# A change to a kernel

A Trainium2 kernel in Tile. Each change is traced through the code before it is run; then its result is given, and at the end why.

## The inputs

From the reference program:

~~~python
D_MODEL = 1024
BATCH = 1
SEQ = 256
DEPTH = 2
CTX_LEN = 256
GRID_W = 64
HEAD_DIM = 64
ROPE_BASE = 10000.0
Q_BLOCK = 128
EPS = 1e-6
N_MOD = 9
N_BRANCH = 4
BRANCH_W = D_MODEL // 2
A_Q_HEADS = BRANCH_W // HEAD_DIM
A_KV_HEADS = 2
A_GROUP = A_Q_HEADS // A_KV_HEADS
B_CH = BRANCH_W
CONV_W = 31
C_HEADS = BRANCH_W // (2 * HEAD_DIM)
C_V_DIM = 2 * HEAD_DIM
D_GROUPS = 4
D_GROUP_CH = BRANCH_W // D_GROUPS
D_FF = 256 * ((8 * D_MODEL // 3 + 255) // 256)
ATTN_SCALE = HEAD_DIM ** -0.5
IN_SIZES = (A_Q_HEADS * HEAD_DIM, A_KV_HEADS * HEAD_DIM, A_KV_HEADS * HEAD_DIM,
            2 * B_CH,
            C_HEADS * 2 * HEAD_DIM, C_HEADS * 2 * HEAD_DIM, C_HEADS * C_V_DIM,
            D_GROUPS * D_GROUP_CH,
            N_BRANCH * D_MODEL)
IN_COLS = sum(IN_SIZES)
kernel_name = 'hybrid_prefix_dit_block'
_drawn_inputs = setup_inputs
def setup_inputs(seed: int = 0) -> dict:
    key = jax.random.key(seed)
    ks = jax.random.split(key, 21)
    def nrm(k, shape, scale):
        return jax.random.normal(k, shape, jnp.float32) * scale
    return {
        'x': nrm(ks[0], (BATCH, SEQ, D_MODEL), 1.0),
        'c': nrm(ks[1], (BATCH, D_MODEL), 1.0),
        'ctx': nrm(ks[2], (BATCH, CTX_LEN, D_MODEL), 1.0),
        'c_ctx': nrm(ks[3], (D_MODEL,), 1.0),
        'ada_w': nrm(ks[4], (DEPTH, D_MODEL, N_MOD * D_MODEL), 0.5 * D_MODEL ** -0.5),
        'ada_b': nrm(ks[5], (DEPTH, N_MOD * D_MODEL), 0.01),
        'norm_g': 1.0 + nrm(ks[6], (DEPTH, 3, D_MODEL), 0.02),
        'ffn_w1': nrm(ks[7], (DEPTH, 2, D_MODEL, D_FF), D_MODEL ** -0.5),
        'ffn_w3': nrm(ks[8], (DEPTH, 2, D_MODEL, D_FF), D_MODEL ** -0.5),
        'ffn_w2': nrm(ks[9], (DEPTH, 2, D_FF, D_MODEL), D_FF ** -0.5),
        'w_in': nrm(ks[10], (DEPTH, D_MODEL, IN_COLS), D_MODEL ** -0.5),
        'qk_norm_a': 1.0 + nrm(ks[11], (DEPTH, 2, HEAD_DIM), 0.02),
        'conv_w': nrm(ks[12], (DEPTH, CONV_W, B_CH), CONV_W ** -0.5),
        'conv_b': nrm(ks[13], (DEPTH, B_CH), 0.01),
        'conv_ln_g': 1.0 + nrm(ks[14], (DEPTH, B_CH), 0.02),
        'conv_ln_b': nrm(ks[15], (DEPTH, B_CH), 0.01),
        'diff_lam': nrm(ks[16], (DEPTH, 4, HEAD_DIM), 0.1),
        'diff_subln_g': 1.0 + nrm(ks[17], (DEPTH, C_V_DIM), 0.02),
        'w_branch': nrm(ks[18], (DEPTH, N_BRANCH, BRANCH_W, D_MODEL), BRANCH_W ** -0.5),
        'w_out': nrm(ks[19], (DEPTH, D_MODEL, D_MODEL), D_MODEL ** -0.5),
        'final_g': 1.0 + nrm(ks[20], (D_MODEL,), 0.02),
    }
def setup_inputs(seed=0):
    import zlib
    import numpy as np
    out = dict(_drawn_inputs(seed))
    spreads = {}
    factors = {'ada_b': 3.831,
     'norm_g': 6.366,
     'qk_norm_a': 8.0,
     'conv_b': 30.493,
     'conv_ln_g': 31.728,
     'conv_ln_b': 60.013,
     'diff_lam': 3.535,
     'diff_subln_g': 27.154,
     'final_g': 8.793}
    for name, (base, spread) in spreads.items():
        noise = np.random.default_rng([zlib.crc32(name.encode()), seed]).standard_normal(out[name].shape)
        drawn = base * np.exp(spread * noise) if base else spread * noise
        out[name] = jnp.asarray(drawn.astype(out[name].dtype))
    for name, factor in factors.items():
        out[name] = (out[name] * factor).astype(out[name].dtype)
    return out
~~~

## The kernel

This version passes the check below. Parts that the changes do not touch are left out, as marked.

~~~python
import math
from contextlib import ExitStack, nullcontext
import numpy as np
import concourse.bacc as bacc
import concourse.bass as bass
import concourse.tile as tile
from concourse import mybir
from concourse.bass_utils import run_bass_kernel_spmd
F32 = mybir.dt.float32
F32R = mybir.dt.float32r
AF = mybir.ActivationFunctionType
ALU = mybir.AluOpType
AX = mybir.AxisListType
E = mybir.EngineType
PSUM = bass.MemoryType.PSUM
L, D, FF = 2, 1024, 2816
DB, FB = D // 128, FF // 128
T = 256
EPS = 1e-6
A_Q, A_K, A_V, B_A, B_G, C_Q, C_K, C_V, D_U, GATE = (
    0, 512, 640, 768, 1280, 1792, 2304, 2816, 3328, 3840)
TAPS = 31
PAD = 15
LAT, CTX, ALL = slice(0, T), slice(T, 2 * T), slice(0, 2 * T)
N_CHUNKS = L * ((2 * 3 * DB * FB + DB * 62 + 16 * DB + 64) // 8 + 72)
def a_cols(j):
    return np.concatenate([np.arange(64 * j, 64 * j + 64), np.arange(256 + 64 * j, 256 + 64 * j + 64)])
SMALL = {}
# ... lines 29 to 36 left out
N_SMALL = _at + 24
CONSTS = {}
# ... lines 39 to 43 left out
N_CONST = _at
EARLY = CONSTS["cos"][0]
def constants():
    out = np.zeros((128, N_CONST), np.float32)
    def put(name, a):
        o, w = CONSTS[name]
        out[:, o:o + w] = a
# ... lines 51 to 55 left out
    ang = np.tile(np.concatenate([row, row, col, col], axis=1).T, (2, 1))
# ... lines 57 to 70 left out
def lambda_init(l):
    return 0.8 - 0.6 * math.exp(-0.3 * l)
def spread(main, *sides):
    total, at = sum(c for c, _ in main), 0.0
    done = [0] * len(sides)
    for c, step in main:
        step()
        at += c
        for i, side in enumerate(sides):
            upto = min(len(side), int(len(side) * at / total + 1e-6))
            for f in side[done[i]:upto]:
                f()
            done[i] = upto
def stepped(steps, costs):
    return [(c, lambda: next(steps)) for c in costs]
class Chunk:
    def __init__(self, hi, lo):
        self.hi, self.lo = hi, lo
    def __getitem__(self, k):
        return self.hi[:, k], self.lo[:, k]
    def wide(self, k):
        return tuple(t[:, k:k + 4].rearrange("p a b -> p (a b)") for t in (self.hi, self.lo))
class Build:
    def __init__(self, nc, tc, es, d):
        self.nc, self.tc, self.d = nc, tc, d
        self.order = []
        self.after = self.region = None
        pool = lambda name, **kw: es.enter_context(tc.tile_pool(name=name, **kw))
# ... lines 99 to 104 left out
        self.small = f.tile([128, N_SMALL], F32, name="small")
        self.const = f.tile([128, EARLY], F32, name="const")
        self.h = f.tile([128, DB, 2 * T], F32, name="h")
        self.nh = f.tile([128, DB, 2 * T], F32R, name="nh")
        self.nl = f.tile([128, DB, 2 * T], F32R, name="nl")
        self.st = f.tile([128, DB, 32], F32, name="st")
        self.mod = [f.tile([128, 72, 2], F32, name=f"mod{l}") for l in range(L)]
        self.lam = [f.tile([128, 4], F32, name=f"lam{l}") for l in range(L)]
        self.eps = f.tile([128, 1], F32, name="eps")
        self.zero = f.tile([128, 1], F32, name="zero")
    def sm(self, *key):
        o, w = SMALL[key if len(key) > 1 else key[0]]
        return self.small[:, o:o + w]
    def cst(self, name):
        o, w = CONSTS[name]
        return self.const[:, o:o + w] if o < EARLY else self.late[:, o - EARLY:o - EARLY + w]
    def temp(self, name, n=512):
        return self.tmp.tile([128, n], F32, tag="t", name=name, bufs=4)
    def held(self, name, n=512):
        return self.tmp.tile([128, n], F32, tag="held", name=name, bufs=2)
    def acc(self, name):
        return self.ps.tile([128, 512], F32, tag="acc", name=name, bufs=2)
    def pair(self, name):
        return self.ps.tile([128, 512], F32, tag="pair", name=name, bufs=2)
    def aux(self, name):
        return self.ps.tile([128, 512], F32, tag="aux", name=name, bufs=4)
    def raw(self, desc, pool=None, tag="raw", bufs=3, soon=True):
        i = len(self.order)
        self.order.append(desc)
        r = (pool or self.wp).tile([128, 1024], F32, tag=tag, name=f"{tag}{i}", bufs=bufs)
        with self.tc.high_priority() if soon else nullcontext():
            self.nc.sync.dma_start(out=r, in_=self.d["wst"][i])
        return r
    def cut(self, r, low="vector", pool=None, bufs=3, into=None):
        i = len(self.order)
        with self.tc.high_priority():
            if into is None:
                hi, lo = ((pool or self.wp).tile([128, 8, 128], F32R, tag=n, name=f"{n}{i}", bufs=bufs) for n in ("hi", "lo"))
            else:
                hi, lo = (into[:, c].rearrange("p (a b) -> p a b", a=8) for c in (0, 1))
            hv, lv = (t.rearrange("p a b -> p (a b)") for t in (hi, lo))
            self.nc.scalar.activation(out=hv, in_=r, func=AF.Copy)
            getattr(self.nc, low).tensor_tensor(out=lv, in0=r, in1=hv.bitcast(F32), op=ALU.subtract)
        return Chunk(hi, lo)
    def chunk(self, desc):
        return self.cut(self.raw(desc))
    def columns(self, name, idx, cols):
        return [(name, idx, np.arange(128 * k, 128 * k + 128), cols) for k in range(8)]
    def column(self, name, idx, cols):
        return self.chunk(self.columns(name, idx, cols))
    def mm3(self, out, w, x, start, stop):
        mm = self.nc.tensor.matmul
        mm(out, w[0], x[0], start=start, stop=False)
        mm(out, w[0], x[1], start=False, stop=False)
        mm(out, w[1], x[0], start=False, stop=stop)
    def split(self, hi, lo, src, scale=1.0):
        nc = self.nc
        nc.scalar.activation(out=hi, in_=src, func=AF.Copy, scale=scale)
        if scale == 1.0:
            nc.vector.tensor_tensor(out=lo, in0=src, in1=hi.bitcast(F32), op=ALU.subtract)
        else:
            nc.vector.scalar_tensor_tensor(out=lo, in0=src, scalar=scale, in1=hi.bitcast(F32), op0=ALU.mult,
                                           op1=ALU.subtract)
    def n(self, k, cols):
        return self.nh[:, k, cols], self.nl[:, k, cols]
    def start(self, pool):
# ... lines 171 to 176 left out
        first = [(f"p{n}_{i}", f"ffn_w{n}", i) for i in (0, 1) for n in (1, 3)]
        groups = [range(a, b) for a, b in ((0, 1), (1, 2), (2, 4), (4, 6), (6, 8))]
        loaded = (1, 2, 3, 4, 4)
        for gi, group in enumerate(groups):
# ... lines 181 to 186 left out
            raw.append(pool.tile([128, DB, 256 * n], F32, name=f"adaraw{gi}"))
# ... lines 188 to 198 left out
        for cols in (LAT, CTX):
            q = pool.tile([128, DB, T], F32, tag="q", name=f"q{cols.start}", bufs=1)
# ... lines 201 to 235 left out
        c = pool.tile([128, 2, D], F32, tag="q", name="condrow", bufs=1)
        nc.sync.dma_start(out=c, in_=d["cond"])
        nc.scalar.activation(out=c, in_=c, func=AF.Silu)
        self.cond = self.dram.tile([128, 2, D], F32, name="cond", tag="cond", bufs=1)
        nc.sync.dma_start(out=self.cond, in_=c)
    def ada(self, l, m, pool):
        nc = self.nc
        raw, st = [], {}
        def load(k):
            raw.append(self.raw([("ada_w", (l,), np.arange(128 * k, 128 * k + 128),
                                  (m * D + 32 * g + (np.arange(DB) * 128)[:, None] + np.arange(32)[None, :]).ravel())
                                 for g in range(4)], pool, "adaraw", DB - 1, False))
        def step(k):
            if k == 0:
                st["ps"] = self.aux(f"ada{l}{m}")
            for g in range(4):
                nc.tensor.matmul(st["ps"][32 * g:32 * g + 32, 0:256], self.st[:, k, :], raw[k][:, 256 * g:256 * g + 256],
                                 start=k == 0, stop=k == DB - 1)
            if k == 0:
                load(DB - 1)
        def end():
            t = self.temp(f"adat{l}{m}", 256)
            nc.vector.transpose(out=t, in_=st["ps"][:, 0:256])
            self.modulated(l, m, t.rearrange("p (b r) -> p b r", r=32)[:, :, 0:2])
        for k in range(DB - 1):
            load(k)
        return [lambda k=k: step(k) for k in range(DB)], end
    def ada_rows(self, l, ms, cond, products):
        nc = self.nc
        nc.sync.dma_start(out=cond, in_=self.cond)
        def step(m, b):
            r = self.raw([("ada_w.T", (l,), m * D + 128 * b + np.arange(128), np.arange(D))])
            for s in range(2):
                nc.vector.scalar_tensor_tensor(out=products[:, s], in0=r, scalar=1.0, in1=cond[:, s], op0=ALU.mult,
                                               op1=ALU.mult, accum_out=self.mod[l][:, m * DB + b, s:s + 1])
            if b == DB - 1:
                self.modulated(l, m, self.mod[l][:, m * DB:(m + 1) * DB, :])
        return [lambda m=m, b=b: step(m, b) for m in ms for b in range(DB)]
    def modulated(self, l, m, x, blocks=slice(0, DB)):
        nc = self.nc
        n = blocks.stop - blocks.start
        v = self.mod[l][:, m * DB + blocks.start:m * DB + blocks.stop, :]
        wide = lambda a: a[:, blocks].unsqueeze(2).broadcast_to([128, n, 2])
        nc.vector.tensor_tensor(out=v, in0=x, in1=wide(self.sm("ada_b", l)[:, m * DB:(m + 1) * DB]), op=ALU.add)
        if m in (1, 4, 7):
            nc.vector.scalar_tensor_tensor(out=v, in0=v, scalar=1.0,
                                           in1=wide(self.sm("norm_g", l)[:, (m // 3) * DB:(m // 3 + 1) * DB]),
                                           op0=ALU.add, op1=ALU.mult)
        elif m in (2, 8):
            nc.vector.tensor_scalar(out=v, in0=v, scalar1=0.5, scalar2=None, op0=ALU.mult)
    def square(self, b, cols):
        nc = self.nc
        n = cols.stop - cols.start
        if b == 0:
            if cols.start == 0:
                self.ssum = self.held("ssum")
            nc.scalar.activation(out=self.ssum[:, cols], in_=self.h[:, b, cols], func=AF.Square)
            return lambda: None
        s = self.aux(f"sq{b}")
        nc.scalar.activation(out=s[:, 0:n], in_=self.h[:, b, cols], func=AF.Square)
        return lambda: nc.vector.tensor_tensor(out=self.ssum[:, cols], in0=self.ssum[:, cols], in1=s[:, 0:n], op=ALU.add)
    def rstd(self, x, n, count, name, heads=1):
# ... lines 298 to 303 left out
        r = self.tmp.tile([128, 8], F32, tag="rs", name=f"{name}_s", bufs=2)
        nc.vector.tensor_reduce(out=r[:, 0:m], in_=ps[:, 0:n].rearrange("p (m f) -> p m f", m=m), axis=AX.X, op=ALU.add)
        nc.scalar.activation(out=r[:, 0:m], in_=r[:, 0:m], func=AF.Sqrt, scale=1.0 / count, bias=self.eps)
        nc.vector.reciprocal(out=r[:, 0:m], in_=r[:, 0:m])
        w = self.tmp.tile([128, 512], F32, tag="rstd", name=f"{name}_w", bufs=1)
        nc.vector.tensor_copy(out=w[:, 0:n].rearrange("p (m f) -> p m f", m=m),
                              in_=r[:, 0:m].unsqueeze(2).broadcast_to([128, m, n // m]))
        def turn(ps=ps):
            for i in range(nt):
                nc.tensor.transpose(ps[:, 128 * i:128 * i + 128], w[:, 128 * i:128 * i + 128], self.cst("ident"))
            return ps[:, 0:n]
        return turn
    def norm_parts(self, l, which, s, r, pooled=()):
# ... lines 317 to 320 left out
        def mods(b):
            i = 3 * which * DB + b
            return md[:, i + DB, s:s + 1], md[:, i, s:s + 1]
        def start(b):
            t[b] = self.temp(f"nt{b}", T)
            scale, shift = mods(b)
            if b in pooled:
                nc.vector.tensor_tensor(out=t[b], in0=self.h[:, b, cols], in1=r, op=ALU.mult)
                nc.gpsimd.tensor_scalar(out=t[b], in0=t[b], scalar1=scale, scalar2=shift, op0=ALU.mult, op1=ALU.add)
            else:
                nc.vector.scalar_tensor_tensor(out=t[b], in0=self.h[:, b, cols], scalar=scale, in1=r, op0=ALU.mult,
                                               op1=ALU.mult)
        def high(b):
            if b in pooled:
                nc.scalar.activation(out=self.nh[:, b, cols], in_=t[b], func=AF.Copy)
            else:
                nc.scalar.activation(out=self.nh[:, b, cols], in_=t[b], func=AF.Identity, bias=mods(b)[1])
        def low(b):
            hi, lo = self.nh[:, b, cols], self.nl[:, b, cols]
            if b in pooled:
                nc.gpsimd.tensor_tensor(out=lo, in0=t[b], in1=hi.bitcast(F32), op=ALU.subtract)
            else:
                nc.vector.scalar_tensor_tensor(out=lo, in0=t[b], scalar=mods(b)[1], in1=hi.bitcast(F32), op0=ALU.add,
                                               op1=ALU.subtract)
        return start, high, low
    def norm(self, l, which, s, r):
        pooled = (3, 6)
        start, high, low = self.norm_parts(l, which, s, r, pooled)
        def step(i):
            if i - 2 in pooled:
                low(i - 2)
            if i < DB:
                start(i)
            if 0 <= i - 1 < DB:
                high(i - 1)
            if i >= 2 and i - 2 not in pooled:
                low(i - 2)
        return [lambda i=i: step(i) for i in range(DB + 2)]
    def norm_rstd(self, l, which, s):
        return self.rstd(self.ssum[:, (LAT, CTX)[s]], T, D, f"n{l}{which}{s}")
    def park(self, cols):
        self.parked = self.dram.tile([DB, 128, 512], F32, name="parked", tag="parked", bufs=1)
        for b in range(DB):
            self.nc.sync.dma_start(out=self.parked[b, :, cols], in_=self.h[:, b, cols])
    def project(self, l, m, b, block, n, x, w, h0=None, warm=False):
        p = self.acc(f"pr{l}{m}{b}")
        for k in range(n):
            self.mm3(p[:, 0:w], block(b, k), [t[:, 0:w] for t in x(k)], k == 0, k == n - 1)
            if k == n - 1:
                self.epilogue(l, m, b, p, slice(0, w), h0)()
                if warm:
                    t = self.tmp.tile([128, 1], F32, tag="warm", name="warm", bufs=1)
                    self.nc.scalar.activation(out=t, in_=self.ssum[:, 0:1], func=AF.Sqrt)
            if k % 8 == 7 or k == n - 1:
                yield
    def epilogue(self, l, m, b, p, cols, h0=None):
        h = self.h[:, b]
        for s, c in enumerate((LAT, CTX)):
            if cols.start <= c.start < cols.stop:
                self.nc.vector.scalar_tensor_tensor(out=h[:, c], in0=p[:, c], scalar=self.mod[l][:, m * DB + b, s:s + 1],
                                                    in1=(h if h0 is None else h0)[:, c], op0=ALU.mult, op1=ALU.add)
        return self.square(b, cols)
    def close(self, l, m, last, block, n, x, w, h0s, closing, fill=(), fill_end=None, early=0):
        l2, which, first = closing
        two = lambda i: (self.acc, self.pair) if i < 2 else (self.aux, self.aux)
        banks = {b: [p(f"{n}{l}{m}{b}") for p, n in zip(two(i), ("pr", "prc"))] for i, b in enumerate(reversed(last))}
        def product(s, b, k):
            c = (LAT, CTX)[s]
            self.mm3(banks[b][s][:, c], block(b, k), [t[:, c] for t in x(k)], k == 0, k == n - 1)
# ... lines 390 to 394 left out
        for b, k in todo:
            block(b, k)
        raws = [self.raw(c) for c in first]
        self.region = self.tc.manual_schedule(engines={E.PE, E.DVE, E.Activation, E.Pool})
        self.region.__enter__()
        self.first = []
        split = lambda i, low="vector": self.first.append(self.cut(raws[i], low))
        for b, k in todo:
            product(0, b, k)
            if k == n - 1:
                self.epilogue(l, m, b, banks[b][0], LAT, h0s.get(b))()
                if w == T:
                    split(len(self.first), "gpsimd")
        beside = [lambda a=a: product(1, *a) for a in todo] if w > T else list(fill)
        for f in beside[:4]:
# ... lines 410 to 413 left out
        if w == T:
            split(2, "gpsimd")
        elif not early:
            split(0, "gpsimd")
        r = turn()
        for f in beside[8:]:
# ... lines 420 to 423 left out
            def end(b):
                adds[b] = self.epilogue(l, m, b, banks[b][1], CTX, h0s.get(b))
# ... lines 426 to 436 left out
        if not early:
            split(1)
        split(2, "gpsimd")
        self.after = self.context(l2, which)
    def context(self, l, which):
        turn = []
        def norm():
            for f in self.norm(l, which, 1, turn[0]()):
                f()
        return [lambda: turn.append(self.norm_rstd(l, which, 1)), norm]
    def halves(self, banks, widths):
        alone = not self.after
        for part in (LAT, CTX):
            todo = [(i, k) for i, n in enumerate(widths) if n >= part.stop for k in range(DB)]
            for i, k in sorted(todo, key=lambda x: x[1]) if alone else todo:
                self.mm3(banks[i][:, part], self.first[i][k], self.n(k, part), k == 0, k == DB - 1)
                if part is LAT and (i, k) in ((0, 7), (1, 2)) and self.after:
                    self.after.pop(0)()
        self.region.__exit__(None, None, None)
    def ffn_first(self, l, j):
        return [self.columns(n, (l, j), np.arange(128 * i, 128 * i + 128))
                for n, i in (("ffn_w1", 0), ("ffn_w3", 0), ("ffn_w1", 1))]
    def ffn(self, l, j, streams, rounds, closing):
# ... lines 460 to 462 left out
        with self.tc.tile_pool(name=f"ffn{l}{j}", bufs=1) as pool:
            gh = pool.tile([128, FB, w], F32R, name="gh")
            gl = pool.tile([128, FB, w], F32R, name="gl")
            spare = lambda i, name, dt: pool.tile([128, 2, D], dt, tag=f"spare{i}", name=name, bufs=1)
# ... lines 467 to 473 left out
            def column(name, i, key, bank):
                if key in early:
                    return early[key]
                wk = self.column(name, (l, j), np.arange(128 * i, 128 * i + 128))
                p = bank(key)
                for k in range(DB):
                    self.mm3(p[:, cols], wk[k], self.n(k, cols), k == 0, k == DB - 1)
                return p
            def up(i):
                p1 = column("ffn_w1", i, f"p1_{i}", self.acc)
                yield
                p3 = column("ffn_w3", i, f"p3_{i}", self.pair)
                s = self.temp(f"s{i}")
                nc.scalar.activation(out=s[:, cols], in_=p1[:, cols], func=AF.Silu)
                nc.vector.tensor_tensor(out=s[:, cols], in0=s[:, cols], in1=p3[:, cols], op=ALU.mult)
                self.split(gh[:, i, cols], gl[:, i, cols], s[:, cols])
                yield
            def block(m, k):
                c, r = divmod(m * FB + k, 8)
                if c not in chunks:
                    raw = self.raw([("ffn_w2", (l, j), np.arange(128 * k, 128 * k + 128),
                                     np.arange(128 * b, 128 * b + 128)) for b, k in todo[8 * c:8 * c + 8]])
                    at = c - (DB * FB // 8 - 5) if closing else -1
                    chunks[c] = self.cut(raw, into=spare(at, f"w2_{c}", F32R) if at in (0, 1) else None)
                return chunks[c][r]
# ... lines 499 to 502 left out
            main += [s for b in range(last) for s in stepped(down(b), (8, 8, 6))]
            spread(main[:8])
            if l == j == 0:
                self.lambdas()
            spread(main[8:-3], self.ada_rows(*rounds, spare(0, "cond", F32), spare(1, "prods", F32)) if rounds else ())
            spread(main[-3:])
            if closing:
                self.close(l, m, (DB - 2, DB - 1), block, FB, lambda k: (gh[:, k], gl[:, k]), w, {}, closing, early=4)
    def lambdas(self):
# ... lines 512 to 517 left out
        for l, lam in enumerate(self.lam):
            init = lambda_init(l)
            nc.vector.tensor_reduce(out=lam[:, 0:2], in_=pv[:, 2 * l:2 * l + 2], axis=AX.X, op=ALU.add)
            nc.scalar.activation(out=lam[:, 0:2], in_=lam[:, 0:2], func=AF.Exp)
            nc.vector.tensor_tensor(out=lam[:, 2:3], in0=lam[:, 1:2], in1=lam[:, 0:1], op=ALU.subtract)
            nc.vector.tensor_scalar(out=lam[:, 2:3], in0=lam[:, 2:3], scalar1=-init, scalar2=None, op0=ALU.add)
            nc.vector.tensor_scalar(out=lam[:, 3:4], in0=self.sm("sub_g", l), scalar1=1.0 - init, scalar2=None,
                                    op0=ALU.mult)
    def mixing_first(self, l):
        return [self.columns("w_in", (l,), np.arange(c, c + 128)) for c in (A_K, A_V, B_G)]
    def mixing(self, l, closing):
        nc = self.nc
        S = 2 if l == 0 else 1
# ... lines 531 to 533 left out
        with self.tc.tile_pool(name=f"mix{l}", bufs=2) as mp:
            tl = lambda tag, name, bufs, shape=(128, 512), dt=F32: mp.tile(list(shape), dt, tag=tag, name=name,
                                                                            bufs=bufs)
            early = {"ak": self.pair("ak"), "av": self.pair("av"), "bg0": self.acc("bg0")}
            self.late = mp.tile([128, N_CONST - EARLY], F32, name="late", bufs=1)
# ... lines 539 to 543 left out
            def y_tiles(br, i):
                if (br, i) not in y:
                    y[br, i] = (tl("yh", f"yh{br}{i}", 8, (128, w), F32R), tl("yl", f"yl{br}{i}", 8, (128, w), F32R))
                return y[br, i]
            def win(base, n, name, columns=None):
                if name in early:
                    return early[name]
                wk = self.column("w_in", (l,), np.arange(base, base + 128) if columns is None else columns)
                p = self.acc(name)
                for k in range(DB):
                    self.mm3(p[:, 0:n], wk[k], self.n(k, slice(0, n)), k == 0, k == DB - 1)
                return p
            cw = tl("cw", "cw", 1, (128, 4, TAPS))
            nc.vector.tensor_scalar(out=cw, in0=self.sm("conv_w", l).rearrange("p (i k) -> p i k", k=TAPS),
                                    scalar1=0.5, scalar2=None, op0=ALU.mult)
            conv_out = [tl(f"cv{i}", f"cv{i}", 1, (128, S, T)) for i in range(4)]
            pads, half = {}, {}
            def b_gate(i):
                p = win(B_G + 128 * i, w, f"bg{i}")
                half[i] = self.temp(f"bth{i}")
                nc.scalar.activation(out=half[i][:, 0:w], in_=p[:, 0:w], func=AF.Tanh, scale=0.5)
            def b_value(i):
                p = win(B_A + 128 * i, w, f"ba{i}")
                yp = tl("yp", f"yp{i}", 2, (128, S, T + 2 * PAD))
                nc.gpsimd.memset(yp[:, :, 0:PAD], 0.0)
                nc.gpsimd.memset(yp[:, :, PAD + T:], 0.0)
                nc.vector.scalar_tensor_tensor(out=yp[:, :, PAD:PAD + T],
                                               in0=half[i][:, 0:w].rearrange("p (s t) -> p s t", t=T), scalar=1.0,
                                               in1=p[:, 0:w].rearrange("p (s t) -> p s t", t=T),
                                               op0=ALU.add, op1=ALU.mult)
                pads[i] = yp
            def taps(i, k0, k1):
                o, yp = conv_out[i], pads[i]
                for k in range(k0, k1):
                    x, wk = yp[:, :, k:k + T], cw[:, i, k:k + 1]
                    if k == 0:
                        (nc.gpsimd if i == 1 else nc.vector).tensor_scalar(out=o, in0=x, scalar1=wk, scalar2=self.sm("conv_b", l)[:, i:i + 1],
                                                op0=ALU.mult, op1=ALU.add)
                    elif i == 1:
                        q = tl("tap", f"tap{k}", 1, (128, S, T))
                        nc.gpsimd.tensor_scalar(out=q, in0=x, scalar1=wk, scalar2=self.zero, op0=ALU.mult,
                                                op1=ALU.add)
                        nc.gpsimd.tensor_tensor(out=o, in0=o, in1=q, op=ALU.add)
                    else:
                        nc.vector.scalar_tensor_tensor(out=o, in0=x, scalar=wk, in1=o, op0=ALU.mult, op1=ALU.add)
            cn = {}
            def conv_mean():
                o = [t.rearrange("p s t -> p (s t)") for t in conv_out]
                s = self.temp("cs")
                nc.vector.tensor_tensor(out=s[:, 0:w], in0=o[0], in1=o[1], op=ALU.add)
                for i in (2, 3):
                    nc.vector.tensor_tensor(out=s[:, 0:w], in0=s[:, 0:w], in1=o[i], op=ALU.add)
                ps = self.aux("cmean")
                nc.tensor.matmul(ps[:, 0:w], self.cst("ones"), s[:, 0:w], start=True, stop=True)
                s2 = self.held("cs2")
                for i in range(4):
                    nc.vector.scalar_tensor_tensor(out=o[i], in0=ps[:, 0:w], scalar=-1.0 / 512, in1=o[i],
                                                   op0=ALU.mult, op1=ALU.add)
                    if i == 0:
                        nc.scalar.activation(out=s2[:, 0:w], in_=o[i], func=AF.Square)
                    else:
                        q = self.temp(f"csq{i}")
                        nc.scalar.activation(out=q[:, 0:w], in_=o[i], func=AF.Square)
                        nc.vector.tensor_tensor(out=s2[:, 0:w], in0=s2[:, 0:w], in1=q[:, 0:w], op=ALU.add)
                cn["s2"] = s2
            def conv_rstd():
                cn["r"] = self.rstd(cn["s2"][:, 0:w], w, 512, f"cln{l}")
            def conv_turn():
                cn["r"] = cn["r"]()
            def conv_norm(i):
                o = conv_out[i].rearrange("p s t -> p (s t)")
                nc.vector.tensor_tensor(out=o, in0=o, in1=cn["r"], op=ALU.mult)
                nc.gpsimd.tensor_scalar(out=o, in0=o, scalar1=self.sm("ln_g", l)[:, i:i + 1],
                                        scalar2=self.sm("ln_b", l)[:, i:i + 1], op0=ALU.mult, op1=ALU.add)
                t = self.temp(f"cth{i}")
                nc.scalar.activation(out=t[:, 0:w], in_=o, func=AF.Tanh, scale=0.5)
                nc.vector.scalar_tensor_tensor(out=o, in0=t[:, 0:w], scalar=1.0, in1=o, op0=ALU.add, op1=ALU.mult)
                yh, yl = y_tiles(1, i)
                self.split(yh, yl, o, 0.5)
            fsd, fab = {}, {}
            def f_columns(g):
                p = win(D_U + 128 * g, w, f"du{g}")
                u = self.temp(f"u{g}")
                nc.scalar.activation(out=u[:, 0:w], in_=p[:, 0:w], func=AF.Copy)
                uv = u[:, 0:w].rearrange("p (s e t) -> p s e t", e=2, t=128)
                sd = tl("e", f"sd{g}", 4, (128, S, 2, 128))
                nc.vector.tensor_tensor(out=sd[:, :, 0], in0=uv[:, :, 0], in1=uv[:, :, 1], op=ALU.add)
                nc.vector.tensor_tensor(out=sd[:, :, 1], in0=uv[:, :, 0], in1=uv[:, :, 1], op=ALU.subtract)
                fsd[g] = sd
            def f_channels(g):
                for s in range(S):
                    q = self.aux(f"fa{g}{s}")
                    for e in range(2):
                        nc.tensor.matmul(q[:, 256 * e:256 * e + 256], fsd[g][:, s, e], self.cst("chan"), start=True,
                                         stop=True)
                    a = tl("pt", f"ab{g}{s}", 4, (128, 2, 2, 128))
                    nc.scalar.activation(out=a.rearrange("p e c f -> p (e c f)"), in_=q, func=AF.Copy)
                    fab[g, s] = a
            def f_tokens(g):
                o = self.aux(f"fo{g}")
                for s in range(S):
                    for e, (cn_, sn_) in enumerate((("ce", "se"), ("co", "so"))):
                        v = o[:, 256 * s + 128 * e:256 * s + 128 * e + 128]
                        nc.tensor.matmul(v, fab[g, s][:, e, 0], self.cst(cn_), start=True, stop=False)
                        nc.tensor.matmul(v, fab[g, s][:, e, 1], self.cst(sn_), start=False, stop=True)
                yh, yl = y_tiles(3, g)
                src = o[:, 0:w].rearrange("p (s e r) -> p s r e", s=S, e=2)
                form = lambda a: a.rearrange("p (s r e) -> p s r e", s=S, e=2)
                self.split(form(yh), form(yl), src)
            def rope(t):
                rot = self.temp("rot", T)
                nc.vector.stream_shuffle(out=rot, in_=t[:, LAT], mask=[(i + 16) % 32 for i in range(32)])
                nc.vector.tensor_tensor(out=t[:, LAT], in0=t[:, LAT], in1=self.cst("cos"), op=ALU.mult)
                nc.vector.tensor_tensor(out=rot, in0=rot, in1=self.cst("sin"), op=ALU.mult)
                nc.vector.tensor_tensor(out=t[:, LAT], in0=t[:, LAT], in1=rot, op=ALU.add)
            HALF = ((slice(0, 64), slice(64, 128)), (slice(64, 128), slice(0, 64)))
            def stack_q(t, n, name):
                out = []
                for a, (own, other) in enumerate(HALF):
                    sq = tl("sq", f"{name}{a}", 4, (128, w), F32R)
                    nc.scalar.activation(out=sq[own, 0:n], in_=t[own, 0:n], func=AF.Copy)
                    nc.vector.tensor_tensor(out=sq[other, 0:n], in0=t[own, 0:n], in1=sq[own, 0:n].bitcast(F32),
                                            op=ALU.subtract)
                    out.append(sq)
                return out
            def stack_k(t, name):
                out = []
                for a, (own, other) in enumerate(HALF):
                    kh = tl("kk", f"{name}h{a}", 6, (128, 512), F32R)
                    kl = tl("kk", f"{name}l{a}", 6, (128, 512), F32R)
                    for dst in (own, other):
                        nc.scalar.activation(out=kh[dst], in_=t[own], func=AF.Copy)
                    nc.vector.tensor_tensor(out=kl[own], in0=t[own], in1=kh[own].bitcast(F32), op=ALU.subtract)
                    nc.vector.tensor_copy(out=kl[other], in_=kl[own].bitcast(F32))
                    out.append((kh, kl))
                return out
            def qk_normed(p, n, g, name):
                t, s = self.held(f"{name}t"), self.temp(f"{name}s")
                nc.scalar.activation(out=t[:, 0:n], in_=p[:, 0:n], func=AF.Copy)
                nc.scalar.activation(out=s[:, 0:n], in_=p[:, 0:n], func=AF.Square)
                turn = self.rstd(s[:, 0:n], n, 64, name, 2)
                def finish():
                    nc.vector.scalar_tensor_tensor(out=t[:, 0:n], in0=t[:, 0:n], scalar=g, in1=turn(), op0=ALU.mult,
                                                   op1=ALU.mult)
                    rope(t)
                    return t
                return finish
            def scores(sq, kt, qt, name):
                keys = ALL if qt < 2 else CTX
                nk = keys.stop - keys.start
                qs = slice(128 * qt, 128 * qt + 128)
                p = self.aux(f"s{name}")
                nc.tensor.matmul(p[:, 0:nk], sq[:, qs], kt[0][:, keys], start=True, stop=False)
                nc.tensor.matmul(p[:, 0:nk], sq[:, qs], kt[1][:, keys], start=False, stop=True)
                st = tl("stat", f"st{name}", 4, (128, 2))
                nc.vector.tensor_reduce(out=st[:, 0:1], in_=p[:, 0:nk], axis=AX.X, op=ALU.max, negate=True)
                e = tl("e", f"e{name}", 4)
                nc.scalar.activation(out=e[:, 0:nk], in_=p[:, 0:nk], func=AF.Exp, bias=st[:, 0:1],
                                     accum_out=st[:, 1:2])
                nc.vector.reciprocal(out=st[:, 1:2], in_=st[:, 1:2])
                return e, st, nk
            def scaled(e, nk, by):
                nc.vector.tensor_scalar(out=e[:, 0:nk], in0=e[:, 0:nk], scalar1=by, scalar2=None, op0=ALU.mult)
            def turned(e, nk, name):
                p = self.aux(f"tp{name}")
                for k in range(nk // 128):
                    nc.tensor.transpose(p[:, 128 * k:128 * k + 128], e[:, 128 * k:128 * k + 128], self.cst("ident"))
                t = tl("pt", f"pt{name}", 4)
                nc.scalar.activation(out=t[:, 0:nk], in_=p[:, 0:nk], func=AF.Copy)
                return t
            va = tl("va", "va", 1, (128, 4, 128))
            qg = tl("qg", "qg", 1, (128, 1))
            nc.vector.tensor_scalar(out=qg, in0=self.sm("qk_g", l)[:, 0:1], scalar1=0.125, scalar2=None, op0=ALU.mult)
            ak, aq, ae, at = [], {}, {}, {}
            def a_k():
                turn = qk_normed(win(A_K, 512, "ak"), 512, self.sm("qk_g", l)[:, 1:2], f"ak{l}")
                return lambda: ak.extend(stack_k(turn(), "ak"))
            def a_v():
                p = win(A_V, 512, "av")
                t = self.temp("avt")
                nc.scalar.activation(out=t, in_=p, func=AF.Copy)
                tp = self.aux("avp")
                for k in range(4):
                    nc.tensor.transpose(tp[:, 128 * k:128 * k + 128], t[:, 128 * k:128 * k + 128], self.cst("ident"))
                nc.scalar.activation(out=va.rearrange("p a b -> p (a b)"), in_=tp, func=AF.Copy)
            def a_q(j):
                aq[j] = qk_normed(win(None, w, f"aq{j}", a_cols(j)), w, qg, f"aq{l}{j}")
            def a_q_turn(j):
                aq[j] = stack_q(aq[j](), w, f"aq{j}")
            def a_scores(j, qt):
                for a in range(2):
                    e, st, nk = scores(aq[j][a], ak[a], qt, f"a{j}{qt}{a}")
                    scaled(e, nk, st[:, 1:2])
                    ae[j, qt, a] = e, nk
            def a_turn(j, qt):
                at[j, qt] = [turned(*ae[j, qt, a], f"a{j}{qt}{a}") for a in range(2)]
            def a_values(j, qt):
                yh, yl = y_tiles(0, j)
                o = self.aux(f"ao{j}{qt}")
                n, k0 = (4, 0) if qt < 2 else (2, 2)
                for k in range(n):
                    for a in range(2):
                        nc.tensor.matmul(o[64 * a:64 * a + 64, 0:128], va[:, k0 + k, 64 * a:64 * a + 64],
                                         at[j, qt][a][:, 128 * k:128 * k + 128], start=k == 0, stop=k == n - 1)
                qs = slice(128 * qt, 128 * qt + 128)
                self.split(yh[:, qs], yl[:, qs], o[:, 0:128])
            vc = tl("vc", "vc", 1, (128, 4, 512))
            lam = self.lam[l]
            cvp, cq, ck, ce, ct, co, cr = [], {}, {}, {}, {}, {}, {}
            def c_v(k2):
# ... lines 754 to 764 left out
                if k2 == DB - 2:
                    for t in range(4):
                        nc.scalar.activation(out=vc[:, t], in_=cvp[t], func=AF.Copy)
            def c_q(h):
                p = win(C_Q + 128 * h, w, f"cq{h}")
                t = self.held(f"cqt{h}")
                nc.scalar.activation(out=t[:, 0:w], in_=p[:, 0:w], func=AF.Copy, scale=0.125)
                rope(t)
                cq[h] = stack_q(t, w, f"cq{h}")
            def c_k(h):
                p = win(C_K + 128 * h, 512, f"ck{h}")
                t = self.held(f"ckt{h}")
                nc.scalar.activation(out=t, in_=p, func=AF.Copy)
                rope(t)
                ck[h] = stack_k(t, f"ck{h}")
            def c_scores(h, qt):
                e0, s0, nk = scores(cq[h][0], ck[h][0], qt, f"c{h}{qt}0")
                e1, s1, nk = scores(cq[h][1], ck[h][1], qt, f"c{h}{qt}1")
                nc.vector.tensor_tensor(out=s1[:, 1:2], in0=s1[:, 1:2], in1=lam[:, 2:3], op=ALU.mult)
                scaled(e1, nk, s1[:, 1:2])
                nc.vector.scalar_tensor_tensor(out=e0[:, 0:nk], in0=e0[:, 0:nk], scalar=s0[:, 1:2], in1=e1[:, 0:nk],
                                               op0=ALU.mult, op1=ALU.add)
                ce[h, qt] = e0, nk
            def c_turn(h, qt):
                ct[h, qt] = turned(*ce[h, qt], f"c{h}{qt}")
            def c_values(h, qt):
                s = qt // 2
                if qt == 0:
                    co[h] = self.held(f"oc{h}")
                oc = co[h]
                n, k0 = (4, 0) if s == 0 else (2, 2)
                o = self.aux(f"co{h}{qt}")
                for k in range(n):
                    nc.tensor.matmul(o[:, 0:128], vc[:, k0 + k, 128 * h:128 * h + 128],
                                     ct[h, qt][:, 128 * k:128 * k + 128], start=k == 0, stop=k == n - 1)
                nc.scalar.activation(out=oc[:, 128 * qt:128 * qt + 128], in_=o[:, 0:128], func=AF.Copy)
            def c_norm(h, qt):
                if qt == 2 * S - 1:
                    oc, q = co[h], self.temp(f"oq{h}")
                    nc.scalar.activation(out=q[:, 0:w], in_=oc[:, 0:w], func=AF.Square)
                    cr[h] = self.rstd(q[:, 0:w], w, 128, f"cs{l}{h}")
            def c_out(h, qt):
                if qt == 2 * S - 1:
                    oc = co[h][:, 0:w]
                    nc.vector.scalar_tensor_tensor(out=oc, in0=oc, scalar=lam[:, 3:4], in1=cr[h](), op0=ALU.mult,
                                                   op1=ALU.mult)
                    self.split(*y_tiles(2, h), oc)
            gates = {}
            def gate(br, m):
                p = win(GATE + br * D + 128 * m, w, f"g{br}{m}")
                gates[br, m] = tl("gate", f"gt{br}{m}", 3, (128, w))
                nc.scalar.activation(out=gates[br, m], in_=p[:, 0:w], func=AF.Tanh, scale=0.5)
            def branch(br, m2, first):
                rows = (lambda k: a_cols(k)) if br == 0 else (lambda k: np.arange(128 * k, 128 * k + 128))
                ch = self.chunk([("w_branch", (l, br), rows(k), np.arange(128 * m, 128 * m + 128))
                                 for m in (m2, m2 + 1) for k in range(4)])
                for m in (m2, m2 + 1):
                    p = self.pair(f"b{br}{m}")
                    for k in range(4):
                        self.mm3(p[:, 0:w], ch[(m - m2) * 4 + k], y[br, k], k == 0, k == 3)
                    t = z[m] if first else self.temp(f"bt{br}{m}", w)
                    nc.vector.scalar_tensor_tensor(out=t, in0=gates[br, m], scalar=1.0, in1=p[:, 0:w], op0=ALU.add,
                                                   op1=ALU.mult)
                    if not first:
                        nc.gpsimd.tensor_tensor(out=z[m], in0=t, in1=z[m], op=ALU.add)
            def finish(ms):
                for m in ms:
                    self.split(self.nh[:, m, cols], self.nl[:, m, cols], z[m], 0.5)
            def merge(br, first=False, last=False):
                out = [(8, lambda m=m: gate(br, m)) for m in range(3)]
                for m2 in range(0, DB, 2):
                    out.append((8, lambda m2=m2: branch(br, m2, first)))
                    out += [(8, lambda m=m: gate(br, m)) for m in (m2 + 3, m2 + 4) if m < DB]
                    if last and m2 >= 4:
                        out.append((0, lambda m2=m2: finish(range(6) if m2 == 4 else (m2, m2 + 1))))
                return out
            h0, columns = {}, {}
            last = tuple(range(DB - 1 - S, DB))
            def block(b, k):
                if b not in columns:
                    columns[b] = self.column("w_out", (l,), np.arange(128 * b, 128 * b + 128))
                return columns[b][k]
            def fetch(b):
                h0[b] = tl("pt", f"h0{b}", 4)
                nc.sync.dma_start(out=h0[b][:, cols], in_=self.parked[b, :, cols])
            mixed = lambda k: (self.nh[:, k], self.nl[:, k])
            def out_proj(b):
                fetch(b)
                next(self.project(l, 5, b, block, DB, mixed, w, h0[b], b == DB - len(last) - 1))
            pairs = [(j, qt) for j in range(4) for qt in range(2 * S)]
            n = len(pairs)
            def lagged(stages, extra):
                side = []
                lag = max(d for d, _ in stages)
                for i in range(n + lag):
                    side += extra.get(i, [])
                    for d, f in stages:
                        if 0 <= i - d < n:
                            side.append(lambda f=f, a=pairs[i - d]: f(*a))
                return side
            per = 2 * S
            side_a = lagged([(0, a_scores), (1, a_turn), (2, a_values)],
                            {per * j - d: [lambda f=f, j=j: f(j)] for j in range(1, 4) for d, f in ((2, a_q), (1, a_q_turn))})
            side_c = lagged([(0, c_scores), (1, c_turn), (3, c_out), (2, c_values), (2, c_norm)],
                            {per * h - 1: [lambda h=h: c_q(h), lambda h=h: c_k(h)] for h in range(1, 4)})
            conv = [lambda i=i, k=k: taps(i, k, min(k + 3, TAPS)) for i in range(4) for k in range(0, TAPS, 3)]
            nconv = len(conv) // 4
            conv_tail = [conv_mean, conv_rstd, conv_turn] + [lambda i=i: conv_norm(i) for i in range(4)]
            turn = a_k()
            a_v()
            b_gate(0)
            b_value(0)
            turn()
            for k in range(0, DB, 2):
                c_v(k)
            a_q(0)
            b_gate(1)
            a_q_turn(0)
            b_value(1)
            def four(g):
                return [(8, lambda: f_columns(g)), (8, lambda: f_columns(g + 1)), (8 * S, lambda: f_channels(g)),
                        (4 * S, lambda: f_tokens(g)), (8 * S, lambda: f_channels(g + 1)),
                        (4 * S, lambda: f_tokens(g + 1))]
            spread([(8, lambda: c_q(0)), (8, lambda: c_k(0)), (8, lambda: b_gate(2)), (8, lambda: b_value(2))]
                   + four(0), side_a, conv[:2 * nconv])
            spread(merge(0, first=True) + [(8, lambda: b_gate(3)), (8, lambda: b_value(3))] + four(2) + merge(3),
                   side_c, conv[2 * nconv:3 * nconv], [lambda: None] * (3 * nconv) + conv[3 * nconv:])
            spread(merge(2), conv_tail)
            spread(merge(1, last=True) + [(8, lambda b=b: out_proj(b)) for b in range(last[0])])
            fill, fill_end = self.ada(1, 8, mp) if l == 1 else ((), None)
            for f in fill[:1]:
                f()
            for b in last:
                fetch(b)
            self.close(l, 5, last, block, DB, mixed, w, h0, closing, fill[1:], fill_end)
    def run(self):
        nc = self.nc
        self.region = self.tc.manual_schedule(engines={E.PE, E.DVE, E.Activation, E.Pool, E.SP})
        self.region.__enter__()
        with self.tc.tile_pool(name="first", bufs=1) as pool:
            self.start(pool)
        self.region.__exit__(None, None, None)
        self.ffn(0, 0, (0, 1), (0, range(2, 9)), (0, 1, self.mixing_first(0)))
        self.mixing(0, (0, 2, self.ffn_first(0, 1)))
        self.ffn(0, 1, (0, 1), (1, range(4)), (1, 0, self.ffn_first(1, 0)))
        self.ffn(1, 0, (0, 1), (1, range(4, 8)), (1, 1, self.mixing_first(1)))
        self.mixing(1, (1, 2, self.ffn_first(1, 1)))
        self.ffn(1, 1, (0,), (), None)
        gain = self.sm("final_g")
        pooled = (0, 1)
        for b in pooled:
            h = self.h[:, b, LAT]
            nc.gpsimd.tensor_scalar(out=h, in0=h, scalar1=gain[:, b:b + 1], scalar2=self.zero, op0=ALU.mult, op1=ALU.add)
        turn = self.rstd(self.ssum[:, LAT], T, D, "final")
        r = turn()
        copy = self.temp("final_r", T)
        nc.scalar.activation(out=copy, in_=turn(self.aux("final2")), func=AF.Copy)
        for b in range(DB):
            h = self.h[:, b, LAT]
            if b in pooled:
                nc.gpsimd.tensor_tensor(out=h, in0=h, in1=copy, op=ALU.mult)
            else:
                nc.vector.scalar_tensor_tensor(out=h, in0=h, scalar=gain[:, b:b + 1], in1=r, op0=ALU.mult,
# ... lines 928 to 930 left out
def small_params(a):
    out = np.zeros((128, N_SMALL), np.float32)
    def put(key, v):
        o, w = SMALL[key]
        out[:, o:o + w] = v
    fm = lambda v: v.reshape(-1, 128).T
    for l in range(L):
        put(("ada_b", l), fm(a["ada_b"][l]))
        put(("norm_g", l), fm(a["norm_g"][l].reshape(-1)))
        put(("conv_w", l), a["conv_w"][l].reshape(TAPS, 4, 128).transpose(2, 1, 0).reshape(128, -1))
        put(("conv_b", l), fm(a["conv_b"][l]))
        put(("ln_g", l), fm(a["conv_ln_g"][l]))
        put(("ln_b", l), fm(a["conv_ln_b"][l]))
# ... lines 944 to 948 left out
def kernel(**inputs):
# ... lines 950 to 959 left out
    d = {n: nc.dram_tensor(n, v.shape, F32, kind="ExternalInput").ap() for n, v in arrays.items()}
    d["wst"] = nc.dram_tensor("wst", (N_CHUNKS, 128, 1024), F32, kind="ExternalInput").ap()
    d["out"] = nc.dram_tensor("out", (128, 8, T), F32, kind="ExternalOutput").ap()
# ... lines 963 to 982 left out
~~~

## The check

Each version is built for the chip and then run in the instruction-level simulator with its race detector on. The run must end, and the outputs must be finite and agree with the reference within bounds. A version can fail by a data race, a semaphore race, a deadlock, NaN or inf, wrong values, a read of memory that it has not written, or a refusal by the build. The simulator fills memory that was never written with NaN and refuses most reads of bytes that still belong to an earlier tile. Tile gives a tile its slot at its first write; tiles of one tag take their slots in the order in which the code first writes them, while other ready work may be reordered; a deadlock over slots is found when the kernel is built.

## Change 1, to the kernel above

~~~diff
--- before.py
+++ after.py
@@ -577,13 +577,8 @@
                 for k in range(k0, k1):
                     x, wk = yp[:, :, k:k + T], cw[:, i, k:k + 1]
                     if k == 0:
-                        (nc.gpsimd if i == 1 else nc.vector).tensor_scalar(out=o, in0=x, scalar1=wk, scalar2=self.sm("conv_b", l)[:, i:i + 1],
+                        nc.vector.tensor_scalar(out=o, in0=x, scalar1=wk, scalar2=self.sm("conv_b", l)[:, i:i + 1],
                                                 op0=ALU.mult, op1=ALU.add)
-                    elif i == 1:
-                        q = tl("tap", f"tap{k}", 1, (128, S, T))
-                        nc.gpsimd.tensor_scalar(out=q, in0=x, scalar1=wk, scalar2=self.zero, op0=ALU.mult,
-                                                op1=ALU.add)
-                        nc.gpsimd.tensor_tensor(out=o, in0=o, in1=q, op=ALU.add)
                     else:
                         nc.vector.scalar_tensor_tensor(out=o, in0=x, scalar=wk, in1=o, op0=ALU.mult, op1=ALU.add)
             cn = {}
@@ -636,7 +631,7 @@
                     for e in range(2):
                         nc.tensor.matmul(q[:, 256 * e:256 * e + 256], fsd[g][:, s, e], self.cst("chan"), start=True,
                                          stop=True)
-                    a = tl("pt", f"ab{g}{s}", 4, (128, 2, 2, 128))
+                    a = tl("ab", f"ab{g}{s}", 2, (128, 2, 2, 128))
                     nc.scalar.activation(out=a.rearrange("p e c f -> p (e c f)"), in_=q, func=AF.Copy)
                     fab[g, s] = a
             def f_tokens(g):
@@ -703,7 +698,7 @@
                 nc.vector.reciprocal(out=st[:, 1:2], in_=st[:, 1:2])
                 return e, st, nk
             def scaled(e, nk, by):
-                nc.vector.tensor_scalar(out=e[:, 0:nk], in0=e[:, 0:nk], scalar1=by, scalar2=None, op0=ALU.mult)
+                nc.scalar.activation(out=e[:, 0:nk], in_=e[:, 0:nk], func=AF.Copy, scale=by)
             def turned(e, nk, name):
                 p = self.aux(f"tp{name}")
                 for k in range(nk // 128):
@@ -882,14 +877,16 @@
             a_q_turn(0)
             b_value(1)
             def four(g):
-                return [(8, lambda: f_columns(g)), (8, lambda: f_columns(g + 1)), (8 * S, lambda: f_channels(g)),
-                        (4 * S, lambda: f_tokens(g)), (8 * S, lambda: f_channels(g + 1)),
-                        (4 * S, lambda: f_tokens(g + 1))]
-            spread([(8, lambda: c_q(0)), (8, lambda: c_k(0)), (8, lambda: b_gate(2)), (8, lambda: b_value(2))]
-                   + four(0), side_a, conv[:2 * nconv])
-            spread(merge(0, first=True) + [(8, lambda: b_gate(3)), (8, lambda: b_value(3))] + four(2) + merge(3),
-                   side_c, conv[2 * nconv:3 * nconv], [lambda: None] * (3 * nconv) + conv[3 * nconv:])
-            spread(merge(2), conv_tail)
+                return [(8, lambda: f_columns(g)), (8, lambda: f_columns(g + 1)), (3, lambda: f_channels(g)),
+                        (3, lambda: f_tokens(g)), (3, lambda: f_channels(g + 1)), (3, lambda: f_tokens(g + 1))]
+            def b_block(i):
+                return [(8, lambda: b_gate(i)), (8, lambda: b_value(i))]
+            first = merge(3, first=True)
+            at1, at2 = 2 * nconv + 2, 3 * nconv
+            spread(four(0) + four(2) + first[:6] + b_block(2) + first[6:] + [(8, lambda: c_q(0)), (8, lambda: c_k(0))],
+                   side_a, conv[:at1])
+            spread(b_block(3) + merge(0), side_c, conv[at1:at2])
+            spread(merge(2), conv[at2:] + conv_tail)
             spread(merge(1, last=True) + [(8, lambda b=b: out_proj(b)) for b in range(last[0])])
             fill, fill_end = self.ada(1, 8, mp) if l == 1 else ((), None)
             for f in fill[:1]:
~~~

### Trace

1. Diff in order.
- Hunk 1, `taps`: the `i == 1` route on the Pool queue goes, with tag `"tap"` (1 buffer, (128, S, T)). All taps run on Vector.
- Hunk 2, `f_channels`: `a` moves from tag `"pt"` (4) to a new tag `"ab"` (2 buffers, (128, 2, 2, 128)).
- Hunk 3, `scaled`: Vector `tensor_scalar` becomes `nc.scalar.activation(... Copy, scale=by)`, in place on `e`.
- Hunk 4, schedule: new costs in `four`; `b_block`; `merge(3, first=True)` comes first; the conv list is cut at `at1`, `at2`; it touches tags yh, yl, yp, gate, e, t, and `z`.

2. Hunk 1. For i = 1, k = 0 writes `o` from `yp`, and k = 1..30 use `in0=x, scalar=wk, in1=o`, the form already used by i = 0, 2, 3. Operands are SBUF fp32 with a [P,1] pointer scalar. The arithmetic is the same sum. `self.zero` stays in use elsewhere. Nothing is lost.

3. Hunk 3. `by` is `st[:, 1:2]` or `s1[:, 1:2]`, [128,1] SBUF fp32, and ScalarE accepts a per-partition pointer scale. The reciprocal on Vector writes it before, and Tile tracks that dependency. In `c_scores`, the lambda product on `s1` precedes `scaled(e1, ...)`. Values are unchanged up to rounding.

4. Hunk 2, slots. With S = 2, `f_channels(0)` writes ab00 and ab01, `f_tokens(0)` reads both, `f_channels(1)` then wants two slots. `four` lists channels(g), tokens(g), channels(g+1), tokens(g+1), so each pair's reads are written before the next pair. The last trip, g = 3, follows the same pattern. Two slots suffice, no cycle.

5. Hunk 4, conv indices. `range(0, 31, 3)` has 11 entries, so nconv = 11, at1 = 24, at2 = 33, and there are 44 entries. First spread costs: `four` = 28 each, 56; merge = 12 items of 8 = 96; b_block 16; c_q and c_k 16; total 184. Entries 22 and 23 are `taps(2, 0, 3)` and `taps(2, 3, 6)`. Entry 22 needs 24*at/184 >= 23, so at >= 176.3, reached at 184. `b_value(2)` ends at 56 + 48 + 16 = 120, so `pads[2]` exists. Entries 24..32 are the rest of i = 2, and 33..43 are i = 3, after `b_value(3)` at the start of spread 2. No missing key.

6. yp slots, 2. Before `b_value(2)` the sum is 112, so 14 entries are out and yp0's 11 are all written. yp3 needs yp1's slot, whose readers are entries 11..21 of spread 1. Both are available.

7. yh/yl, 8 slots. y3 takes four and y0 four in spread 1. y2 first appears in `c_out` of spread 2, when merge(3) has already written its last reads of y3. y1 in `conv_norm` comes after merge(0), the last reader of y0. This order holds.

8. Gates, 3 slots: `first[:6]` is g0, g1, g2, branch(0), g3, g4; held across b_block are 2, 3, 4, and then branch(2) reads 2 and 3. It fits.

9. Tag e, 4 slots. Order is sd0, two for scores 0, two for scores 1, sd1. The fifth waits for `a_turn` of pair 0, which needs the first pair's e tiles, an aux bank and a `pt` slot for each; the waiting score holds one of four aux banks. That resolves. sd0 and sd1 are freed by `f_channels`, which need nothing later. `pt` is under less pressure than before.

10. `z[m]`: the first write is now by merge(3, first=True), and the later merges add into it. All later branches use `first` False. The definition of `z` is left out; the parking of `h` and the refetch by `fetch` suggest that it lies in `self.h`.

11. Space: is the +4096 for `ab` less 2048 for `tap` small against the slack? Add the floor of the old kernel in mixing(0), w = 512, in bytes per partition.
- wp: raw 3*4096 = 12288, hi and lo 24576: 36864.
- h, nh, nl: 3*16384 = 49152. st 1024, mod 1152, lam and eps and zero 40.
- small: ada_b 144, norm_g 48, conv_w 248, conv_b/ln_g/ln_b 24, qk_g 4, sub_g 2, final_g 8 columns = 478, at least 1912.
- const plus late, together: ident 128, ones 128, cos 256, sin 256, chan 256, four of 128: 1536 columns = 6144.
- tmp: t 8192, held 4096, rstd 2048, rs and warm 68: 14404.
Fixed sum: 36864 + 49152 + 2216 + 1912 + 6144 + 14404 = 110692.

12. The mix pool without late: yh and yl 32768, cw 496, cv 8192, yp 2*2288 = 4576, tap 2048, e 8192, pt 8192, sq 8192, kk 12288, stat 32, va 2048, vc 8192, qg 4, gate 6144. Sum 101364. Old total is at least 212056, with `z` counted as nothing. The Trainium skill, under SBUF size, gives 224 KiB active less 16 KiB of scratch, about 208 KiB = 212992. The passing kernel fits with at most 936 bytes to spare.

13. New total: 212056 - 2048 + 4096 = 214104, which is 1112 over 212992. Padding and unseen columns only raise it. Could some tile not coexist? wp, tmp and the fixed pool are entered in `es` for the whole build, and all tags listed belong to the one `mp` pool. Could `w` be 256 in layer 0? `conv_out` is (128, S, T) with S = 2 and is combined with `s[:, 0:w]`, so w = 512. The sum stands. Layer 1 has w = 256 and is a separate case that is reached later.

14. Other unprinted parts (`__init__`, `rstd`, `close`) do not reduce these sizes. The one soft point is the exact limit, given as approximate; it would have to be over 1 KiB larger for the change to fit.

15. Weighing: order, slots, operands and values all close. The space sum does not: the new `"ab"` tag adds 4 KiB where removing `"tap"` frees 2 KiB, against less than 1 KiB of slack. The expectation is an allocation failure while building mixing(0), before any simulation.

Verdict before the run: the build refuses it (chance of passing: 30 in 100).

### Result

The version was refused by the build.

~~~text
ValueError: Not enough space for pool "mix0" with 106.15625 kb per partition, max_allocated=0 in MemoryType.SB. There was 104.5625 kb per partition left
  Pool allocated at kernel.py:534
  line 960, in kernel: with tile.TileContext(nc) as tc, ExitStack() as es:
~~~

## Trying a fix

Steps 11 to 13 found this fault: the message asks 106.15625 kb for pool "mix0" with 104.5625 kb left. The new `"ab"` tag has to give back its 4 KiB; the `"gate"` slots stay idle until `four(0)` and `four(2)` have ended, so they can hold `a`.

~~~diff
--- before.py
+++ after.py
@@ -632,5 +632,5 @@
                         nc.tensor.matmul(q[:, 256 * e:256 * e + 256], fsd[g][:, s, e], self.cst("chan"), start=True,
                                          stop=True)
-                    a = tl("ab", f"ab{g}{s}", 2, (128, 2, 2, 128))
+                    a = tl("gate", f"ab{g}{s}", 3, (128, 2, 2, 128))
                     nc.scalar.activation(out=a.rearrange("p e c f -> p (e c f)"), in_=q, func=AF.Copy)
                     fab[g, s] = a
~~~

mix0 falls by 4 KiB to 102.15625 kb. In layer 1 each gate slot grows from 1 to 2 KiB; with the seven `adaraw` buffers mix1 comes to about 103.9 kb, likely against the same 104.5625, so it fits narrowly. Two live `ab` tiles fit three slots, and every `f_tokens` precedes the first gate. The rest of the new schedule, never yet built, is the larger risk. Chance of passing: 80 in 100.

The patched version passed the check.

The pass confirms the space and the order of the new schedule in the simulator; nothing ran on a chip. The patch cures the fault. It gives up the separate tag: `ab` tiles share three gate slots. The cause says the tag "has to give back its 4 KiB", but mix0 lacked only 1632 bytes. The mix1 figure rests on left-out lines; the pass shows only that mix1 fitted. Hunks 1, 3 and 4 were not tested alone.

## Why change 1 failed

The rule is that each tag takes its own slots, its `bufs` times its largest tile, and that the pool must fit in what is left. It comes from the description of pools and from the message. Before the change these tiles lay in tag `"pt"`, whose four 2048-byte slots exist anyway for `turned` and `fetch`, so they cost no space; that pool had 416 bytes to spare.

On a chip. The build refuses this version, so no program exists and nothing reaches a chip.

The trace in hindsight. Steps 11 to 13 decided it, by adding the pools in bytes. The 936 bytes to spare were stated as an upper bound (the message gives 416), and the 1112 bytes over as a lower bound (the message gives 1632). The sums 110692 and 101364 recount.

The column counts behind `small`, `const` and `late` rested on left-out lines. With `late` at 1280 columns and nothing for `z`, the printed tags give 108532 bytes. Rounding `cw`, `yp`, `stat` and `qg` up to 32 bytes each adds 172, which is the message's figure exactly.

The soft point of step 14, the approximate limit, is settled by the refusal. The slot orders of steps 4 and 6 to 9 were not tested in the refused version. The patched version keeps the schedule and passes, so the orders of steps 6, 7 and 9 hold there; for steps 4 and 8 it puts the `ab` tiles in the three gate slots.

To carry over. When a tile moves from a shared tag to one of its own in a nearly full SBUF pool, add the new tag's buffers times bytes, subtract the tags that vanish and whatever a remaining tag shrinks by through a smaller largest tile or fewer buffers, and compare the result with the slack in bytes, with each tile rounded up to a multiple of 32 bytes.
